# A change to a kernel

A Trainium2 kernel in Tile. Each change is traced through the code before it is run; then its result is given, and at the end why.

## The inputs

From the reference program:

~~~python
D_MODEL = 1024
BATCH = 1
SEQ = 512
DEPTH = 2
CTX_LEN = 256
GRID_W = 64
FOURIER_WIDTH = D_MODEL // 4
N_FOURIER_HEADS = 4
FOURIER_HEAD_DIM = FOURIER_WIDTH // N_FOURIER_HEADS
V_HEAD_DIM = 64
QK_NOPE_DIM = 64
QK_ROPE_DIM = 32
QK_HEAD_DIM = QK_NOPE_DIM + QK_ROPE_DIM
N_MLA_HEADS = (D_MODEL - FOURIER_WIDTH) // V_HEAD_DIM
MLA_WIDTH = N_MLA_HEADS * V_HEAD_DIM
Q_LORA_RANK = 384
KV_LORA_RANK = 128
MIX_WIDTH = FOURIER_WIDTH + MLA_WIDTH
IN_PROJ_WIDTH = FOURIER_WIDTH + Q_LORA_RANK + KV_LORA_RANK + QK_ROPE_DIM
D_FF = 2816
CONV_WIDTH = 3
ROPE_THETA = 10000.0
NORM_EPS = 1e-6
Q_BLOCK = 128
SOFTMAX_SCALE = QK_HEAD_DIM ** -0.5
N_MOD = 6
kernel_name = "hybrid_fourier_mla_convffn_dit"
_drawn_inputs = setup_inputs
def setup_inputs(seed: int = 0) -> dict:
    key = jax.random.key(seed)
    ks = jax.random.split(key, 24)
    f32 = jnp.float32
    def nrm(k, shape, scale):
        return jax.random.normal(k, shape, f32) * scale
    def gain(k, shape):
        return 1.0 + 0.02 * jax.random.normal(k, shape, f32)
    L, D = DEPTH, D_MODEL
    return {
        "x": jax.random.normal(ks[0], (BATCH, SEQ, D), f32),
        "c": jax.random.normal(ks[1], (BATCH, D), f32),
        "ctx": jax.random.normal(ks[2], (BATCH, CTX_LEN, D), f32),
        "c_ctx": jax.random.normal(ks[3], (D,), f32),
        "w_ada": nrm(ks[4], (L, D, N_MOD * D), 0.5 * D ** -0.5),
        "b_ada": nrm(ks[5], (L, N_MOD * D), 0.02),
        "g_mix": gain(ks[6], (L, D)),
        "w_in": nrm(ks[7], (L, D, IN_PROJ_WIDTH), D ** -0.5),
        "w_fourier": nrm(ks[8], (L, FOURIER_WIDTH, FOURIER_WIDTH), FOURIER_WIDTH ** -0.5),
        "b_fourier": nrm(ks[9], (L, FOURIER_WIDTH), 0.02),
        "g_q_a": gain(ks[10], (L, Q_LORA_RANK)),
        "w_q_b": nrm(ks[11], (L, Q_LORA_RANK, N_MLA_HEADS * QK_HEAD_DIM), Q_LORA_RANK ** -0.5),
        "g_kv_a": gain(ks[12], (L, KV_LORA_RANK)),
        "w_kv_b": nrm(ks[13], (L, KV_LORA_RANK, N_MLA_HEADS * (QK_NOPE_DIM + V_HEAD_DIM)), KV_LORA_RANK ** -0.5),
        "w_out": nrm(ks[14], (L, MIX_WIDTH, D), MIX_WIDTH ** -0.5),
        "g_ffn": gain(ks[15], (L, D)),
        "w_up": nrm(ks[16], (L, D, 2 * D_FF), D ** -0.5),
        "w_dw": nrm(ks[17], (L, CONV_WIDTH, 2 * D_FF), CONV_WIDTH ** -0.5),
        "b_dw": nrm(ks[18], (L, 2 * D_FF), 0.02),
        "w_down": nrm(ks[19], (L, D_FF, D), D_FF ** -0.5),
        "g_final": gain(ks[20], (D,)),
    }
def setup_inputs(seed=0):
    import zlib
    import numpy as np
    out = dict(_drawn_inputs(seed))
    spreads = {}
    factors = {'ctx': 4.223,
     'g_mix': 8.0,
     'b_fourier': 8.0,
     'g_q_a': 8.0,
     'g_kv_a': 8.0,
     'g_ffn': 6.201,
     'b_dw': 6.966,
     'g_final': 2.95}
    for name, (base, spread) in spreads.items():
        noise = np.random.default_rng([zlib.crc32(name.encode()), seed]).standard_normal(out[name].shape)
        drawn = base * np.exp(spread * noise) if base else spread * noise
        out[name] = __import__('jax').numpy.asarray(drawn.astype(out[name].dtype))
    for name, factor in factors.items():
        out[name] = (out[name] * factor).astype(out[name].dtype)
    return out
~~~

## The kernel

This version passes the check below.

~~~python
from contextlib import ExitStack
import numpy as np
import concourse.bass as bass
from concourse import mybir
from concourse.masks import make_identity
F32 = mybir.dt.float32
F32R = mybir.dt.float32r
AF = mybir.ActivationFunctionType
ALU = mybir.AluOpType
AX = mybir.AxisListType
DRAM = bass.MemoryType.DRAM
PSUM = bass.MemoryType.PSUM
P = 128
D = 1024
KD = D // P
NL, NC, NT = 512, 256, 768
DEPTH = 2
GRID_W = 64
FW = 256
HD = 64
ROPE = 32
QK = 96
NH = 12
NPAIR = NH // 2
QR = 384
D_FF = 2816
NFF = D_FF // P
EPS = 1e-6
SM_SCALE = float(QK ** -0.5)
THETA = 10000.0
LAT = (0, NL)
CTX = (NL, NT)
FULL = (0, NT)
V_BADA, V_GMIX, V_GFFN, V_GQ, V_GKV, V_BF = 0, 48, 56, 64, 67, 68
NVEC = 70
V_DW, V_BDW, NDW = 0, 132, 176
NF = 258
NFC = 130
def f(ap):
    return ap.bitcast(F32)
def bc(ap, n):
    return ap.unsqueeze(len(ap.shape)).to_broadcast(list(ap.shape) + [n])
class Emit:
    def __init__(self, ctx, tc, A):
        self.tc, self.nc, self.A = tc, tc.nc, A
        nc = self.nc
        e = ctx.enter_context
        self.cp = e(tc.tile_pool(name="cp", bufs=1))
        self.sb = e(tc.tile_pool(name="sb", bufs=1))
        self.ps = e(tc.tile_pool(name="ps", bufs=1, space=PSUM))
        self.dr = e(tc.tile_pool(name="dr", bufs=1, space=DRAM))
        self.uid = 0
    NB = 2
    def nm(self, s):
        self.uid += 1
        return f"{s}_{self.uid}"
    SLOTS = {"H": 16, "x": 8, "q": 8, "k": 8, "v": 6, "p": 9, "qs": 2, "wr": 3, "wh": 4, "wl": 4}
    def t(self, tag, dt=F32, shape=None):
        return self.sb.tile(shape or [P, NT], dt, name=self.nm(tag), tag=tag, bufs=self.SLOTS[tag])
    def big(self):
        return self.ps.tile([P, 1024], F32, name=self.nm("big"), tag="big", bufs=2)
    def sm(self):
        return self.ps.tile([P, 512], F32, name=self.nm("sm"), tag="sm", bufs=4)
    def weight(self, src, nk, m=P, heng="act", leng="dve", tags=("wh", "wl")):
        nc = self.nc
        raw = self.t("wr", F32, [P, nk, m])
        nc.sync.dma_start(out=raw, in_=src)
        step = max(1, 512 // m)
        parts = []
        for i, k0 in enumerate(range(0, nk, step)):
            k1 = min(nk, k0 + step)
            wh = self.t(tags[0], F32R, [P, k1 - k0, m])
            wl = self.t(tags[1], F32R, [P, k1 - k0, m])
            pick = lambda e: e if isinstance(e, str) else e[i % len(e)]
            self.split(wh, wl, raw[:, k0:k1, :], pick(heng), pick(leng))
            parts.append((wh, wl))
        return [(parts[k // step][0][:, k % step, :], parts[k // step][1][:, k % step, :]) for k in range(nk)]
    def split(self, h, l, x, heng="act", leng="dve"):
        nc = self.nc
        if heng == "act":
            nc.scalar.copy(out=h, in_=x)
        elif heng == "dve":
            nc.vector.tensor_copy(out=h, in_=x)
        else:
            nc.gpsimd.tensor_scalar(out=h, in0=x, scalar1=1.0, scalar2=1.0, op0=ALU.mult, op1=ALU.mult)
        eng = nc.vector if leng == "dve" else nc.gpsimd
        eng.tensor_tensor(out=l, in0=x, in1=f(h), op=ALU.subtract)
    def mm3(self, out, w, x, start, stop):
        mm = self.nc.tensor.matmul
        (wh, wl), (xh, xl) = w, x
        mm(out, wh, xh, start=start, stop=False)
        mm(out, wh, xl, start=False, stop=False)
        mm(out, wl, xh, start=False, stop=stop)
    def consts(self):
        nc, A = self.nc, self.A
        cp = self.cp
        self.cc = cp.tile([P, KD, 2], F32, name="cc")
        nc.sync.dma_start(out=self.cc, in_=A["c2"])
        self.sc = cp.tile([P, KD, 32], F32, name="sc")
        nc.vector.memset(self.sc, 0.0)
        nc.scalar.activation(out=self.sc[:, :, 0:2], in_=self.cc, func=AF.Silu)
        self.vec = []
        self.mod = []
        self.A1 = []
        self.A2 = []
        self.gq = []
        for l in range(DEPTH):
            self.vec.append(cp.tile([P, NVEC], F32, name=f"vec{l}"))
            self.mod.append(cp.tile([P, 48, 2], F32, name=f"mod{l}"))
            self.A1.append(cp.tile([P, KD, 2], F32, name=f"a1_{l}"))
            self.A2.append(cp.tile([P, KD, 2], F32, name=f"a2_{l}"))
            self.gq.append(cp.tile([P, 3], F32, name=f"gq{l}"))
        nc.sync.dma_start(out=self.vec[0], in_=A["vec"][0])
        self.ident = cp.tile([P, P], F32, name="ident")
        make_identity(nc, self.ident)
        self.ones = cp.tile([P, P], F32, name="ones")
        nc.vector.memset(self.ones, 1.0)
    def late_consts(self):
        nc, A, cp = self.nc, self.A, self.cp
        self.rope = cp.tile([P, 2, NL], F32, name="rope")
        self.tc.keep_in_program_order(nc.sync.dma_start(out=self.rope, in_=A["rope"]))
        nc.sync.dma_start(out=self.vec[1], in_=A["vec"][1])
        self.gfin = cp.tile([P, KD], F32, name="gfin")
        nc.sync.dma_start(out=self.gfin, in_=A["g_final"])
        for l in range(DEPTH):
            nc.vector.tensor_scalar(out=self.gq[l], in0=self.vec[l][:, V_GQ:V_GQ + 3], scalar1=SM_SCALE, scalar2=None, op0=ALU.mult)
    def ada(self, l, ch, tags):
        nc = self.nc
        ws = []
        for k in range(KD):
            w = self.t(tags[k % (len(tags) - 1)], F32, [P, 512])
            nc.sync.dma_start(out=w, in_=self.A["w_ada"][l, ch, k])
            ws.append(w)
        def run():
            acc = self.sm()
            for k in range(KD):
                g = k % 4
                nc.tensor.matmul(acc[32 * g:32 * g + 32, :], self.sc[:, k, :], ws[k], start=k < 4, stop=k >= 4)
            r = self.t(tags[-1], F32, [P, 512])
            nc.scalar.copy(out=r, in_=acc)
            return lambda: fin(r)
        def fin(r):
            tp = self.sm()
            for q in range(4):
                nc.tensor.transpose(out=tp[:, q * P:(q + 1) * P], in_=r[:, q * P:(q + 1) * P], identity=self.ident)
            c0 = 4 * ch
            m = self.mod[l][:, c0:c0 + 4, :]
            view = tp.rearrange("p (q j s) -> p q s j", q=4, j=4)[:, :, 0:2, :]
            nc.vector.tensor_reduce(out=m, in_=view, axis=AX.X, op=ALU.add)
            nc.vector.tensor_tensor(out=m, in0=m, in1=bc(self.vec[l][:, V_BADA + c0:V_BADA + c0 + 4], 2), op=ALU.add)
            if ch in (8, 9):
                a, v, o, w = self.A2[l], V_GFFN, 4 * (ch % 2), 4
            elif ch < 4:
                a, v, o, w = self.A1[l], V_GMIX, 2 * ch, 2
            else:
                return
            nc.vector.scalar_tensor_tensor(out=a[:, o:o + w, :], in0=m[:, :w, :], scalar=1.0, in1=bc(self.vec[l][:, v + o:v + o + w], 2), op0=ALU.add, op1=ALU.mult)
        return run
    def ada_rows(self):
        nc, A = self.nc, self.A
        cut = NT
        tiles = [(0, c) for c in range(40, 48)] + [(1, c) for c in range(48)]
        groups = [tiles[i:i + 3] for i in range(0, len(tiles), 3)]
        hold = {}
        def start():
            c0, c1, rest = (self.t("p") for _ in range(3))
            for s, c in enumerate((c0, c1)):
                nc.sync.dma_start(out=c, in_=A["c_row"][s:s + 1, :cut].to_broadcast([P, cut]))
                nc.sync.dma_start(out=rest[:, 256 * s:256 * s + 256], in_=A["c_row"][s:s + 1, cut:].to_broadcast([P, D - cut]))
            for c in (c0, c1, rest[:, :512]):
                nc.scalar.activation(out=c[:, :], in_=c[:, :], func=AF.Silu)
            hold["c"] = [(c0, rest[:, 0:256]), (c1, rest[:, 256:512])]
        def load(gi):
            n = len(groups[gi])
            ws = [self.t("p") for _ in range(n)]
            tail = self.t("p", F32, [P, 3, D - cut])
            nc.sync.dma_start(out=tail[:, :n, :], in_=A["w_ada_t"][gi, :, :n, cut:])
            for j in range(n):
                nc.sync.dma_start(out=ws[j], in_=A["w_ada_t"][gi, :, j, :cut])
            hold["w"] = [(ws[j], tail[:, j, :]) for j in range(n)]
        def dots(gi):
            n = len(groups[gi])
            part = self.sb.tile([P, 2, 3, 2], F32, name=self.nm("part"), tag="part", bufs=2)
            ws = hold.pop("w")
            junk = self.t("p")
            for j in range(n):
                for s in range(2):
                    for q in range(2):
                        w = ws[j][q]
                        nc.vector.scalar_tensor_tensor(out=junk[:, :w.shape[-1]], in0=w, scalar=1.0, in1=hold["c"][s][q], op0=ALU.mult, op1=ALU.mult, accum_out=part[:, q, j, s:s + 1])
            i = 0
            while i < n:
                l, c = groups[gi][i]
                m = len([g for g in groups[gi][i:] if g[0] == l])
                mod = self.mod[l][:, c:c + m, :]
                nc.vector.tensor_tensor(out=mod, in0=part[:, 0, i:i + m, :], in1=part[:, 1, i:i + m, :], op=ALU.add)
                nc.vector.tensor_tensor(out=mod, in0=mod, in1=bc(self.vec[l][:, V_BADA + c:V_BADA + c + m], 2), op=ALU.add)
                i += m
        def job(i):
            if i == 0:
                start()
            if i > 0:
                dots(i - 1)
            if i < len(groups):
                load(i)
            else:
                for a, c, v in ((self.A1[1], 8, V_GMIX), (self.A2[1], 32, V_GFFN)):
                    nc.vector.scalar_tensor_tensor(out=a, in0=self.mod[1][:, c:c + KD, :], scalar=1.0, in1=bc(self.vec[1][:, v:v + KD], 2), op0=ALU.add, op1=ALU.mult)
        return [lambda i=i: job(i) for i in range(len(groups) + 1)]
    def stat_begin(self, cnt):
        return {"acc": None, "n": 0, "cnt": cnt}
    def sq_add(self, st, xk):
        nc = self.nc
        sq = self.t("p")[:, :xk.shape[-1]]
        nc.scalar.activation(out=sq, in_=xk, func=AF.Square)
        eps = EPS * st["cnt"] / P
        if st["n"] == 0:
            st["acc"] = sq
        elif st["n"] == 1:
            nc.vector.scalar_tensor_tensor(out=sq, in0=st["acc"], scalar=eps, in1=sq, op0=ALU.add, op1=ALU.add)
            st["acc"] = sq
        else:
            nc.vector.tensor_tensor(out=st["acc"], in0=st["acc"], in1=sq, op=ALU.add)
        st["n"] += 1
    def stat_end(self, st):
        nc = self.nc
        acc, cnt = st["acc"], st["cnt"]
        n = acc.shape[-1]
        if st["n"] == 1:
            nc.vector.tensor_scalar(out=acc, in0=acc, scalar1=EPS * cnt / P, scalar2=None, op0=ALU.add)
        s = self.sm()[:, :n]
        nc.tensor.matmul(s, self.ones, acc, start=True, stop=True)
        y = self.t("p")[:, :n]
        u = self.t("p")[:, :n]
        nc.scalar.activation(out=y, in_=s, func=AF.Ln, scale=1.0 / cnt)
        nc.scalar.activation(out=y, in_=y, func=AF.Exp, scale=-0.5)
        nc.scalar.activation(out=u, in_=y, func=AF.Square)
        nc.vector.scalar_tensor_tensor(out=u, in0=s, scalar=-0.5 / cnt, in1=u, op0=ALU.mult, op1=ALU.mult)
        nc.vector.scalar_tensor_tensor(out=y, in0=u, scalar=1.5, in1=y, op0=ALU.add, op1=ALU.mult)
        return y
    def norm_apply(self, x, rstd, seg, a, b, s, H):
        nc = self.nc
        lo, hi = seg
        n = hi - lo
        for k in range(KD):
            v = self.t("qs")[:, :n]
            nc.vector.scalar_tensor_tensor(out=v, in0=x[k][:, lo:hi], scalar=a[:, k, s:s + 1], in1=rstd, op0=ALU.mult, op1=ALU.mult)
            h, l = H[k]
            nc.scalar.activation(out=h[:, lo:hi], in_=v, func=AF.Identity, bias=b[:, k, s:s + 1])
            nc.vector.scalar_tensor_tensor(out=l[:, lo:hi], in0=v, scalar=b[:, k, s:s + 1], in1=f(h)[:, lo:hi], op0=ALU.add, op1=ALU.subtract)
    def affine(self, x, k0, k1, s, seg, H):
        nc = self.nc
        lo, hi = seg
        for k in range(k0, k1):
            h, l = H[k]
            c = 4 * (k // 2) + 2 + k % 2
            a, b = self.A1[0][:, k, s:s + 1], self.mod[0][:, c, s:s + 1]
            xk = x[k][:, lo:hi]
            nc.scalar.activation(out=h[:, lo:hi], in_=xk, func=AF.Identity, scale=a, bias=b)
            eng = nc.vector if k % 2 == 0 else nc.gpsimd
            eng.tensor_scalar(out=xk, in0=xk, scalar1=a, scalar2=b, op0=ALU.mult, op1=ALU.add)
            nc.vector.tensor_tensor(out=l[:, lo:hi], in0=xk, in1=f(h)[:, lo:hi], op=ALU.subtract)
    def norm_x(self, x, seg):
        lo, hi = seg
        st = self.stat_begin(D)
        for k in range(KD):
            self.sq_add(st, x[k][:, lo:hi])
        return self.stat_end(st)
    def hl(self, tag):
        return self.t(tag, F32R), self.t(tag, F32R)
    def xs(self, p, lo, hi):
        return p[0][:, lo:hi], p[1][:, lo:hi]
    def group(self, names, l):
        accs = {}
        for n in names:
            segs = [LAT] if l == 1 and n[0] in "qf" else [LAT, CTX]
            if n not in ("q1", "f0") or len(names) == 2:
                b = self.big()
                accs[n] = [(b[:, lo:hi], lo, hi) for lo, hi in segs], [(b[:, :segs[-1][1]], 0, segs[-1][1])]
            else:
                pc = [(self.sm()[:, :hi - lo], lo, hi) for lo, hi in segs]
                accs[n] = pc, pc
        return accs
    def feed(self, accs, ws, H, ks, segs=(LAT, CTX)):
        for k in ks:
            for n in accs:
                for acc, lo, hi in accs[n][0]:
                    if (lo, hi) in segs:
                        self.mm3(acc, ws[n][k], self.xs(H[k], lo, hi), k == 0, k == KD - 1)
    def w_in(self, l, H, pre, fillers, begun):
        nc, A = self.nc, self.A
        idx = {"kv": 0, "q0": 1, "q1": 2, "q2": 3, "f0": 4, "f1": 5}
        groups = [("kv", "q0"), ("q1",), ("q2",), ("kr",), ("f0",), ("f1",)] if l == 0 else [("q0", "q1"), ("q2",), ("kv",), ("kr",), ("f0", "f1")]
        raws, U, out = {}, [], {}
        for names in groups:
            if names[0] in begun:
                accs = {n: begun[n] for n in names}
            else:
                accs = self.group(names, l)
                ws = {n: pre.get(n) or (self.weight(A["w_in"][l, idx[n]], KD, heng="pool") if n in idx else self.w_rope(l)) for n in names}
                self.feed(accs, ws, H, range(KD))
            for n in names:
                if n[0] == "f":
                    h, lw = self.hl("v")
                    for a, lo, hi in accs[n][1]:
                        nc.scalar.copy(out=h[:, lo:hi], in_=a)
                        nc.vector.tensor_tensor(out=lw[:, lo:hi], in0=a, in1=f(h)[:, lo:hi], op=ALU.subtract)
                    U.append((h, lw))
                else:
                    r = raws[n] = self.t("p")
                    for a, lo, hi in accs[n][1]:
                        nc.scalar.copy(out=r[:, lo:hi], in_=a)
            if "kv" in names:
                out["ckv"] = self.lowrank_norm([raws["kv"]], self.vec[l][:, V_GKV:V_GKV + 1], P, [LAT, CTX])[0]
            if fillers:
                fillers.pop(0)()
            if "q2" in names:
                out["cq"] = self.lowrank_norm([raws["q0"], raws["q1"], raws["q2"]], self.gq[l], QR, [LAT] if l == 1 else [LAT, CTX])
            if names[0] == "q2":
                out["cs"] = self.dft_c()
                out["tabs"] = self.dft_tabs(0, "q", "k")
        out["U"], out["kr"] = U, raws["kr"]
        return out
    def w_rope(self, l):
        nc = self.nc
        raw = self.t("wr", F32, [P, KD, 1, ROPE])
        nc.sync.dma_start(out=raw, in_=self.A["w_rope"][l].unsqueeze(2))
        parts = []
        for k0 in (0, 4):
            wh, wl = (self.t(t, F32R, [P, 4, 4, ROPE]) for t in ("wh", "wl"))
            src = raw[:, k0:k0 + 4]
            for r in range(4):
                nc.gpsimd.tensor_scalar(out=wh[:, :, r:r + 1, :], in0=src, scalar1=1.0, scalar2=1.0, op0=ALU.mult, op1=ALU.mult)
                nc.gpsimd.tensor_tensor(out=wl[:, :, r:r + 1, :], in0=src, in1=f(wh)[:, :, r:r + 1, :], op=ALU.subtract)
            parts.append([w.rearrange("p k r m -> p k (r m)") for w in (wh, wl)])
        return [(parts[k // 4][0][:, k % 4, :], parts[k // 4][1][:, k % 4, :]) for k in range(KD)]
    def lowrank_norm(self, raws, g, cnt, segs):
        nc = self.nc
        outs = [self.hl("x") for _ in raws]
        for lo, hi in segs:
            st = self.stat_begin(cnt)
            for r in raws:
                self.sq_add(st, r[:, lo:hi])
            y = self.stat_end(st)
            for i, r in enumerate(raws):
                h, l = outs[i]
                nc.vector.scalar_tensor_tensor(out=r[:, lo:hi], in0=r[:, lo:hi], scalar=g[:, i:i + 1], in1=y, op0=ALU.mult, op1=ALU.mult)
                nc.scalar.copy(out=h[:, lo:hi], in_=r[:, lo:hi])
                nc.vector.tensor_tensor(out=l[:, lo:hi], in0=r[:, lo:hi], in1=f(h)[:, lo:hi], op=ALU.subtract)
        return outs
    def rot(self, raw):
        nc = self.nc
        sh = self.t("p")
        nc.vector.stream_shuffle(out=sh[:, :NL], in_=raw[:, :NL], mask=[(i + 16) % 32 for i in range(32)])
        nc.vector.tensor_tensor(out=sh[:, :NL], in0=sh[:, :NL], in1=self.rope[:, 1, :], op=ALU.mult)
        nc.gpsimd.tensor_tensor(out=raw[:, :NL], in0=raw[:, :NL], in1=self.rope[:, 0, :], op=ALU.mult)
        nc.vector.tensor_tensor(out=raw[:, :NL], in0=raw[:, :NL], in1=sh[:, :NL], op=ALU.add)
    def dft_c(self):
        raw, h, l = self.t("qs", F32, [P, 256]), self.t("v", F32R, [P, 256]), self.t("v", F32R, [P, 256])
        self.nc.sync.dma_start(out=raw, in_=self.A["dft_c"])
        self.split(h, l, raw)
        return h, l
    def dft_tabs(self, s, th, tl):
        src = self.A["dft_x"] if s else self.A["dft_l"]
        n, half = src.shape[0], src.shape[-1]
        tabs = []
        for i in range(n):
            raw = self.t("qs", F32, [P, 2, half])
            self.nc.sync.dma_start(out=raw, in_=src[i])
            h, l = self.t(th, F32R, [P, 2, half]), self.t(tl, F32R, [P, 2, half])
            self.split(h, l, raw)
            tabs.append((h, l))
        return tabs
    def fourier(self, l, o, segs, mix):
        nc, A = self.nc, self.A
        cs = o["cs"]
        wf = [self.weight(A["w_four"][l, m], 2) for m in range(2)]
        fT = [self.hl("p") for _ in range(2)]
        for lo, hi in segs:
            n = hi - lo
            tt = n // P
            half = n // 2 + 2
            tabs = o["tabs"] if lo == 0 else self.dft_tabs(1, "H", "H")
            AB = []
            for i in range(tt):
                ps = self.sm()
                for kt in range(2):
                    self.mm3(ps[:, kt * 256:(kt + 1) * 256], self.xs(o["U"][kt], lo + i * P, lo + (i + 1) * P), (cs[0], cs[1]), True, True)
                h, lw = self.t("H", F32R, [P, 512]), self.t("H", F32R, [P, 512])
                nc.scalar.copy(out=h, in_=ps)
                nc.vector.tensor_tensor(out=lw, in0=ps, in1=f(h), op=ALU.subtract)
                AB.append((h, lw))
            for kt in range(2):
                ev, od = self.sm(), self.sm()
                for part, acc in ((0, ev), (1, od)):
                    c0 = kt * 256 + part * P
                    for i in range(tt):
                        self.mm3(acc[:, :half], self.xs(AB[i], c0, c0 + P), (tabs[i][0][:, part, :], tabs[i][1][:, part, :]), i == 0, i == tt - 1)
                hf = n // 2
                raw = self.t("p")[:, :n]
                od_s = self.t("p")[:, :half]
                nc.scalar.copy(out=od_s, in_=od[:, :half])
                nc.vector.tensor_tensor(out=raw[:, 0:hf + 1], in0=ev[:, 0:hf + 1], in1=od_s[:, 0:hf + 1], op=ALU.add)
                nc.vector.tensor_tensor(out=raw[:, n - 1:hf:-1], in0=ev[:, 1:hf], in1=od_s[:, 1:hf], op=ALU.subtract)
                h, lw = fT[kt]
                self.split(h[:, lo:hi], lw[:, lo:hi], raw)
        for m in range(2):
            w = wf[m]
            b = self.big()
            for lo, hi in segs:
                for k in range(2):
                    self.mm3(b[:, lo:hi], w[k], self.xs(fT[k], lo, hi), k == 0, k == 1)
            hi = segs[-1][1]
            h, lw = mix[m]
            bias = self.vec[l][:, V_BF + m:V_BF + m + 1]
            nc.scalar.activation(out=h[:, :hi], in_=b[:, :hi], func=AF.Identity, bias=bias)
            nc.vector.scalar_tensor_tensor(out=lw[:, :hi], in0=b[:, :hi], scalar=bias, in1=f(h)[:, :hi], op0=ALU.add, op1=ALU.subtract)
    def attention(self, l, o, segs, mix, fillers):
        nc, A = self.nc, self.A
        nq = segs[-1][1]
        ckv, cq = o["ckv"], o["cq"]
        K = {}
        kr = o["kr"]
        self.rot(kr)
        krs = self.hl("p")
        self.split(krs[0], krs[1], kr)
        rope_at = [64, 32, 96, 0]
        rows = [slice(0, QK), slice(0, P), slice(0, P), slice(0, P)]
        Q = {}
        def fresh(c):
            K[c], Q[c] = self.hl("k"), self.hl("q")
            r = slice(64, 128) if c % 2 == 0 else slice(0, 64)
            for dst, src in zip(K[c], krs):
                nc.gpsimd.tensor_scalar(out=dst[r, :], in0=f(src)[r, :], scalar1=1.0, scalar2=1.0, op0=ALU.mult, op1=ALU.mult)
            if c:
                r = slice(rope_at[c] ^ 32, (rope_at[c] ^ 32) + 32)
                o = rope_at[c]
                zero = self.ident[r, o:o + 32].unsqueeze(1).to_broadcast([32, nq // 32, 32])
                for dst in Q[c]:
                    nc.gpsimd.tensor_scalar(out=dst[r, :nq].rearrange("p (a b) -> p a b", b=32), in0=zero, scalar1=1.0, scalar2=1.0, op0=ALU.mult, op1=ALU.mult)
        def heads(w, xin, dst, cuts):
            for lo, hi in cuts:
                acc = self.sm()[:, :hi - lo]
                for k in range(len(xin)):
                    self.mm3(acc, w[k], self.xs(xin[k], lo, hi), k == 0, k == len(xin) - 1)
                for j in range(2):
                    h, lw = dst[j]
                    r = slice(64 * j, 64 * j + 64)
                    nc.scalar.copy(out=h[r, lo:hi], in_=acc[r])
                    nc.vector.tensor_tensor(out=lw[r, lo:hi], in0=acc[r], in1=f(h)[r, lo:hi], op=ALU.subtract)
        ropeq = {}
        def project(p):
            c = 2 * (p % 2)
            if p < 2:
                fresh(c), fresh(c + 1)
            heads(self.weight(A["w_k"][l, p], 1, leng="pool"), [ckv], (K[c], K[c + 1]), (LAT, CTX))
            if p % 2 == 0:
                w = self.weight(A["w_q"][l, NPAIR + p // 2], 3, leng="pool")
                raw = ropeq["t"] = self.t("wr", F32, [P, NT])
                for lo, hi in segs:
                    acc = self.sm()[:, :hi - lo]
                    for k in range(3):
                        self.mm3(acc, w[k], self.xs(cq[k], lo, hi), k == 0, k == 2)
                    nc.scalar.copy(out=raw[:, lo:hi], in_=acc)
                self.rot(raw)
            heads(self.weight(A["w_q"][l, p], 3, leng="pool"), cq, (Q[c], Q[c + 1]), segs)
            for j in range(2):
                r = slice(rope_at[c + j], rope_at[c + j] + 32)
                h, lw = Q[c + j]
                self.split(h[r, :nq], lw[r, :nq], ropeq["t"][r, :nq], "pool", "pool")
        def scores(p, qt):
            q0 = qt * P
            Pn = []
            k0, nk = (0, NT) if q0 < NL else (NL, NC)
            for j in range(2):
                c = 2 * (p % 2) + j
                r = rows[c]
                (kh, kl), (qh, ql) = K[c], Q[c]
                if nk == NT:
                    b = self.big()
                    ranges = ((0, 512), (512, 768))
                else:
                    b = self.sm()
                    ranges = ((0, 256),)
                for lo, hi in ranges:
                    self.mm3(b[:, lo:hi], (qh[r, q0:q0 + P], ql[r, q0:q0 + P]), (kh[r, k0 + lo:k0 + hi], kl[r, k0 + lo:k0 + hi]), True, True)
                st = self.sb.tile([P, 4], F32, name=self.nm("st"), tag="st", bufs=6)
                nc.vector.tensor_reduce(out=st[:, 0:1], in_=b[:, :nk], axis=AX.X, op=ALU.max, negate=True)
                e = self.t("p")
                nc.scalar.activation(out=e[:, :nk], in_=b[:, :nk], func=AF.Exp, bias=st[:, 0:1], accum_out=st[:, 1:2])
                nc.vector.reciprocal(out=st[:, 2:3], in_=st[:, 1:2])
                nc.gpsimd.tensor_scalar(out=e[:, :nk], in0=e[:, :nk], scalar1=st[:, 2:3], scalar2=1.0, op0=ALU.mult, op1=ALU.mult)
                Pn.append(e)
            return p, qt, Pn, k0 // P, nk // P
        PT = {}
        def av(u):
            p, qt, Pn, t0, nt = u
            c = (qt % 2) * P
            if c == 0:
                for j in range(2):
                    PT[j] = [self.t("p" if j else "qs", F32, [P, 3, 2 * P]) for _ in range(0, nt, 3)]
            for j in range(2):
                for g, i0 in enumerate(range(0, nt, 3)):
                    n = min(nt, i0 + 3) - i0
                    tp = self.sm()[:, :n * P].rearrange("p (i q) -> p i q", q=P)
                    for i in range(n):
                        nc.tensor.transpose(out=tp[:, i, :], in_=Pn[j][:, (i0 + i) * P:(i0 + i + 1) * P], identity=self.ident)
                    eng = nc.scalar.copy if g == 0 else nc.vector.tensor_copy
                    eng(out=PT[j][g][:, :n, c:c + P], in_=tp)
            if c == 0:
                return
            acc = self.sm()[:, :2 * P]
            for i in range(nt):
                for j in range(2):
                    hd = (2 * p + j) * HD
                    nc.tensor.matmul(acc[64 * j:64 * j + 64], V[t0 + i][:, hd:hd + HD], PT[j][i // 3][:, i % 3, :], start=i == 0, stop=i == nt - 1)
            h, lw = mix[2 + p]
            q = slice((qt - 1) * P, (qt + 1) * P)
            nc.scalar.copy(out=h[:, q], in_=acc)
            nc.vector.tensor_tensor(out=lw[:, q], in0=acc, in1=f(h)[:, q], op=ALU.subtract)
        project(0)
        self.fourier(l, o, segs, mix)
        wv = [self.weight(A["w_v"][l, i], 1, 384)[0] for i in range(2)]
        V = []
        for tt in range(NT // P):
            v = self.t("v")
            for i in range(2):
                acc = self.sm()[:, :384]
                self.mm3(acc, self.xs(ckv, tt * P, tt * P + P), wv[i], True, True)
                (nc.scalar.copy if i == 0 else nc.vector.tensor_copy)(out=v[:, i * 384:i * 384 + 384], in_=acc)
            V.append(v)
        pend = []
        nqt = nq // P
        for p in range(NPAIR):
            mix[2 + p] = self.hl("H")
            for qt in range(nqt):
                u = scores(p, qt)
                if qt == 1 and p + 1 < NPAIR:
                    project(p + 1)
                if len(pend) >= 2:
                    av(pend.pop(0))
                pend.append(u)
                if fillers:
                    fillers.pop(0)()
        while pend:
            av(pend.pop(0))
    def load_x(self, segs, srcs):
        x = [self.t("x") for _ in range(KD)]
        for k in range(KD):
            for (lo, hi), src in zip(segs, srcs):
                self.nc.sync.dma_start(out=x[k][:, lo:hi], in_=src[:, k, :])
        return x
    def ln_exp(self):
        self.tc.keep_in_program_order(self.nc.scalar.preload_act_table_set("natural_log_exp_and_others"))
    def strm(self, lo):
        return 0 if lo < NL else 1
    def project_x(self, load, nk, src, gate, x, segs, done):
        nc = self.nc
        st = [self.stat_begin(D) for _ in segs] if done else None
        nb = self.NB
        order = [(m, (0, 1)) for m in range(nb)]
        order += [(m, (0,)) for m in range(nb, 8)] + [(m, (1,)) for m in range(7, nb - 1, -1)]
        if not done:
            order = [(m, tuple(range(len(segs)))) for m in range(KD)]
        ws = {}
        late = []
        def flush():
            while late:
                s, xm = late.pop(0)
                self.sq_add(st[s], xm)
                if st[s]["n"] == KD:
                    done(s, self.stat_end(st[s]))
        for m, ss in order:
            if m not in ws:
                ws = {**{a: b for a, b in ws.items() if a == m - 1}, m: load(m, ("v", "v") if done and m < 6 and ss == (1,) and m % 2 else ("wh", "wl"))}
            for s in ss:
                lo, hi = segs[s]
                acc = self.sm()[:, :hi - lo]
                for k in range(nk):
                    self.mm3(acc, ws[m][k], self.xs(src(k), lo, hi), k == 0, k == nk - 1)
                xm = x[m][:, lo:hi]
                c = self.strm(lo)
                nc.vector.scalar_tensor_tensor(out=xm, in0=acc, scalar=gate[:, m, c:c + 1], in1=xm, op0=ALU.mult, op1=ALU.add)
                if done:
                    flush()
                    late.append((s, xm))
        flush()
    def w_out(self, l, mix, x, segs, done):
        load = lambda m, tags: self.weight(self.A["w_out"][l, m], KD, leng=("dve", "pool"), tags=tags)
        self.project_x(load, KD, lambda k: mix[k], self.mod[l][:, 16:24, :], x, segs, done)
    def pre_up(self, l):
        return {i: [self.weight(self.A["w_up"][l, i, gv], KD, heng="pool", leng="pool", tags=("q", "k")) for gv in range(2)] for i in range(2)}
    def ffn(self, l, x, H, segs, fillers, pre, done):
        nc = self.nc
        vec = self.sb.tile([P, NDW], F32, name=self.nm("dw"), tag="dw", bufs=1)
        nc.sync.dma_start(out=vec, in_=self.A["dw"][l])
        gt = self.mod[l][:, 40:48, :]
        streams = [LAT, CTX] if segs[-1][1] == NT else [LAT]
        nt = segs[-1][1]
        G = {}
        groups = [(0, 7), (7, 14), (14, 22)]
        def up(i, pre):
            ys, bs = [], []
            ws = pre or [self.weight(self.A["w_up"][l, i, gv], KD) for gv in range(2)]
            for gv in range(2):
                if i % 2 == 0:
                    b = self.big()
                    bs.append({s: b[:, s[0]:s[1]] for s in streams})
                else:
                    bs.append({s: self.sm()[:, :s[1] - s[0]] for s in streams})
            loops = [(gv, k) for k in range(KD) for gv in range(2)] if i == 0 else [(gv, k) for gv in range(2) for k in range(KD)]
            def mms(gv, k, sg):
                s = streams[self.strm(sg[0])]
                self.mm3(bs[gv][s][:, sg[0] - s[0]:sg[1] - s[0]], ws[gv][k], self.xs(H[k], *sg), k == 0, k == KD - 1)
            if pre:
                for sg in segs:
                    for gv, k in loops:
                        mms(gv, k, sg)
            else:
                for gv in range(2):
                    for sg in segs:
                        for k in range(KD):
                            mms(gv, k, sg)
            for gv in range(2):
                ft = gv * NFF + i
                y = self.t("v")
                dw = lambda t: vec[:, V_DW + t * 44 + ft:V_DW + t * 44 + ft + 1]
                for s in streams:
                    s0, s1 = s
                    b = bs[gv][s]
                    n = s1 - s0
                    ys_ = y[:, s0:s1]
                    nc.scalar.activation(out=ys_, in_=b, func=AF.Identity, bias=vec[:, V_BDW + ft:V_BDW + ft + 1], scale=dw(1))
                    nc.vector.scalar_tensor_tensor(out=ys_[:, 1:n], in0=b[:, 0:n - 1], scalar=dw(0), in1=ys_[:, 1:n], op0=ALU.mult, op1=ALU.add)
                    nc.vector.scalar_tensor_tensor(out=ys_[:, 0:n - 1], in0=b[:, 1:n], scalar=dw(2), in1=ys_[:, 0:n - 1], op0=ALU.mult, op1=ALU.add)
                if gv == 0:
                    nc.scalar.activation(out=y[:, :nt], in_=y[:, :nt], func=AF.Silu)
                ys.append(y)
            nc.vector.tensor_tensor(out=ys[1][:, :nt], in0=ys[0][:, :nt], in1=ys[1][:, :nt], op=ALU.mult)
            h, lw = self.t("q", F32R), self.t("k", F32R)
            self.split(h[:, :nt], lw[:, :nt], ys[1][:, :nt])
            G[i] = (h, lw)
        def down(g0, g1, last):
            load = lambda m, tags: self.weight(self.A["w_down"][l, m, :, g0:g1, :], g1 - g0, leng=("dve", "pool") if last else "dve", tags=tags)
            self.project_x(load, g1 - g0, lambda k: G[g0 + k], gt, x, segs if last or len(streams) == 2 else [LAT], done if last else None)
        nxt = 0
        for gi, (g0, g1) in enumerate(groups):
            lastg = gi == len(groups) - 1
            while nxt < min(NFF, g1 + (0 if lastg else 1)):
                up(nxt, pre.get(nxt))
                nxt += 1
                if fillers:
                    fillers.pop(0)()
            if lastg:
                while fillers:
                    fillers.pop(0)()
                self.ln_exp()
                down(g0, g1, True)
                return
            down(g0, g1, False)
    def program(self):
        nc, A = self.nc, self.A
        self.consts()
        x = [self.t("x") for _ in range(KD)]
        idx = {"kv": 0, "q0": 1, "q1": 2, "q2": 3}
        def begin(s, seg, src):
            lo, hi = seg
            for k in range(KD):
                nc.sync.dma_start(out=x[k][:, lo:hi], in_=src[:, k, :])
            rstd = self.norm_x(x, seg)
            for k in range(KD):
                eng = nc.gpsimd if k % 4 == 3 else nc.vector
                eng.tensor_tensor(out=x[k][:, lo:hi], in0=x[k][:, lo:hi], in1=rstd, op=ALU.mult)
        self.ln_exp()
        begin(0, LAT, A["xT"])
        H = [self.hl("H") for _ in range(KD)]
        first = ("kv", "q0")
        runs = [self.ada(0, 0, "qkv")]
        pre = {n: self.weight(A["w_in"][0, idx[n]], KD, leng="pool") for n in first}
        runs.append(self.ada(0, 1, "qkv"))
        begun = self.group(first, 0)
        for i in range(2):
            ks = range(2 * i, 2 * i + 2)
            runs[i]()()
            self.affine(x, ks[0], ks[-1] + 1, 0, LAT, H)
            self.feed(begun, pre, H, ks, [LAT])
        pre["q1"] = self.weight(A["w_in"][0, idx["q1"]], KD, heng="pool", tags=("v", "qs"))
        more = self.group(("q1",), 0)
        self.feed(more, pre, H, range(4), [LAT])
        begun.update(more)
        begin(1, CTX, A["ctxT"])
        self.affine(x, 0, 4, 1, CTX, H)
        self.feed(begun, pre, H, range(4), [CTX])
        runs = [self.ada(0, 2, "qkv"), self.ada(0, 3, "qkv")]
        for i in range(2):
            ks = range(4 + 2 * i, 6 + 2 * i)
            runs[i]()()
            for c, seg in enumerate((LAT, CTX)):
                self.affine(x, ks[0], ks[-1] + 1, c, seg, H)
            self.feed(begun, pre, H, ks)
        self.late_consts()
        spill = None
        for l in range(DEPTH):
            first = l == 0
            segs = [LAT, CTX] if first else [LAT]
            fl = self.ada_jobs(0, range(4, 8), "qkq") if first else []
            o = self.w_in(l, H, pre, fl, begun if first else {})
            while fl:
                fl.pop(0)()
            mix = {m: self.hl("H") for m in range(2)}
            fl = self.ada_jobs(0, range(8, 10), "HH") if first else []
            self.attention(l, o, segs, mix, fl)
            x = self.load_x(segs, [A["xT"], A["ctxT"]] if first else [spill])
            fsegs = segs if first else [(0, 256), (256, 512)]
            pre = self.pre_up(l)
            def normed(s, rstd):
                self.norm_apply(x, rstd, fsegs[s], self.A2[l], self.mod[l][:, 24:32, :], s if first else 0, mix)
            self.w_out(l, mix, x, fsegs, normed)
            nxt = {}
            def next_layer(s, rstd):
                if s == 0:
                    nxt["H"] = [self.hl("H") for _ in range(KD)]
                self.norm_apply(x, rstd, fsegs[s], self.A1[1], self.mod[1][:, 0:8, :], s, nxt["H"])
                if s == 0:
                    nxt["spill"] = self.dr.tile([P, KD, NL], F32, name="spill")
                    for k in range(KD):
                        nc.sync.dma_start(out=nxt["spill"][:, k, :], in_=x[k][:, :NL])
            def final(s, rstd):
                lo, hi = fsegs[s]
                for k in range(KD):
                    y = self.t("p")[:, :hi - lo]
                    nc.vector.scalar_tensor_tensor(out=y, in0=x[k][:, lo:hi], scalar=self.gfin[:, k:k + 1], in1=rstd, op0=ALU.mult, op1=ALU.mult)
                    nc.sync.dma_start(out=A["out"][:, k, lo:hi], in_=y)
            fl = self.ada_rows() if first else []
            self.ffn(l, x, mix, fsegs, fl, pre, next_layer if first else final)
            if first:
                H, pre, spill = nxt["H"], {}, nxt["spill"]
    def ada_jobs(self, l, chunks, tags):
        hold = {}
        def job(c):
            fin = hold.pop("fin", None)
            if fin:
                fin()
            run = hold.pop("run", None)
            if run:
                hold["fin"] = run()
            if c is not None:
                hold["run"] = self.ada(l, c, tags)
        return [lambda c=c: job(c) for c in list(chunks) + [None, None]]
def dft_tables(n):
    half = n // 2 + 2
    i = np.arange(n)[:, None] * np.arange(half)[None, :]
    ang = 2.0 * np.pi * (i % n) / n
    sc = 1.0 / np.sqrt(n)
    t = np.stack([np.cos(ang) * sc, np.sin(ang) * sc], axis=1)
    t[:, :, n // 2 + 1:] = 0.0
    return t.astype(np.float32).reshape(n // P, P, 2, half)
def shape_constants():
    k = np.arange(HD)
    ang = 2.0 * np.pi * ((k[:, None] * k[None, :]) % HD) / HD
    c = np.zeros((P, 256), np.float64)
    for g in range(2):
        s = slice(64 * g, 64 * g + 64)
        c[s, 64 * g:64 * g + 64] = np.cos(ang) / np.sqrt(HD)
        c[s, 128 + 64 * g:192 + 64 * g] = -np.sin(ang) / np.sqrt(HD)
    rows = NL // GRID_W
    nf = ROPE // 4
    inv = np.float32(THETA) ** (-np.arange(nf, dtype=np.float32) / np.float32(nf))
    r = np.repeat(np.arange(rows, dtype=np.float32), GRID_W)
    q = np.tile(np.arange(GRID_W, dtype=np.float32), rows)
    a = np.concatenate([r[:, None] * inv, q[:, None] * inv], axis=-1).astype(np.float32)
    cos, sin = np.cos(a.astype(np.float64)).T, np.sin(a.astype(np.float64)).T
    rope = np.stack([np.concatenate([cos, cos]), np.concatenate([-sin, sin])], axis=1)
    rope = np.tile(rope, (4, 1, 1)).astype(np.float32)
    return {
        "dft_l": dft_tables(NL),
        "dft_x": dft_tables(NC),
        "dft_c": c.astype(np.float32),
        "rope": np.ascontiguousarray(rope),
    }
def mtiles(w, k):
    n = w.shape[-1] // P
    return w.reshape(DEPTH, k, P, n, P).transpose(0, 3, 2, 1, 4)
def feat(v):
    return v.reshape(-1, P).T
def layout(i):
    i = {k: np.asarray(v) for k, v in i.items()}
    a = shape_constants()
    a["xT"] = i["x"][0].reshape(NL, KD, P).transpose(2, 1, 0)
    a["ctxT"] = i["ctx"][0].reshape(NC, KD, P).transpose(2, 1, 0)
    a["c2"] = np.stack([feat(i["c"][0]), feat(i["c_ctx"])], axis=-1)
    perm = [t for k in range(0, KD, 2) for t in (KD + k, KD + k + 1, k, k + 1)]
    w = i["w_ada"][0].reshape(D, 48, P)[:, perm + list(range(2 * KD, 40))]
    a["w_ada"] = w.reshape(1, KD, P, 10, 512).transpose(0, 3, 1, 2, 4)
    cols = np.concatenate([i["w_ada"][0][:, 40 * P:], i["w_ada"][1]], axis=1)
    cols = np.concatenate([cols, cols[:, -P:]], axis=1)
    a["w_ada_t"] = cols.reshape(D, -1, 3, P).transpose(1, 3, 2, 0)
    a["c_row"] = np.concatenate([i["c"], i["c_ctx"][None]], axis=0)
    order = [perm + list(range(2 * KD, 48)), list(range(48))]
    a["vec"] = np.stack([np.concatenate([
        feat(i["b_ada"][l])[:, order[l]], feat(i["g_mix"][l]), feat(i["g_ffn"][l]), feat(i["g_q_a"][l]),
        feat(i["g_kv_a"][l]), feat(i["b_fourier"][l])], axis=1) for l in range(DEPTH)])
    a["dw"] = np.stack([np.concatenate([feat(i["w_dw"][l]), feat(i["b_dw"][l])], axis=1) for l in range(DEPTH)])
    w = i["w_in"]
    a["w_in"] = mtiles(np.concatenate([w[..., 640:768], w[..., 256:640], w[..., 0:256]], axis=-1), KD)
    a["w_rope"] = w[..., 768:800].reshape(DEPTH, KD, P, ROPE).transpose(0, 2, 1, 3)
    q = i["w_q_b"].reshape(DEPTH, QR, NH, QK)
    order = [4 * g + h for g in range(NH // 4) for h in (3, 1, 0, 2)]
    q = np.concatenate([q[..., :64].reshape(DEPTH, QR, 768), q[:, :, order, 64:].reshape(DEPTH, QR, 384)], axis=-1)
    a["w_q"] = mtiles(q, 3)
    kv = i["w_kv_b"].reshape(DEPTH, P, NH, 128)
    a["w_k"] = kv[..., :64].reshape(DEPTH, P, NPAIR, P).transpose(0, 2, 1, 3)
    a["w_v"] = kv[..., 64:].reshape(DEPTH, P, 2, 384).transpose(0, 2, 1, 3)
    a["w_four"] = mtiles(i["w_fourier"], 2)
    a["w_out"] = mtiles(i["w_out"], KD)
    a["w_up"] = mtiles(i["w_up"], KD).reshape(DEPTH, 2, NFF, P, KD, P).transpose(0, 2, 1, 3, 4, 5)
    a["w_down"] = mtiles(i["w_down"], NFF)
    a["g_final"] = feat(i["g_final"])
    return {k: np.ascontiguousarray(v) for k, v in a.items()}
def kernel(**inputs):
    import concourse.bacc as bacc
    import concourse.tile as tile
    from concourse.bass_utils import run_bass_kernel_spmd
    arrays = layout(inputs)
    nc = bacc.Bacc("TRN2", target_bir_lowering=False, num_devices=1)
    A = {}
    for name, v in arrays.items():
        A[name] = nc.dram_tensor(f"in_{name}", v.shape, mybir.dt.from_np(v.dtype), kind="ExternalInput").ap()
    A["out"] = nc.dram_tensor("out_0", (P, KD, NL), F32, kind="ExternalOutput").ap()
    with tile.TileContext(nc, schedule_with_timeline_sim=True) as tc, ExitStack() as ctx:
        Emit(ctx, tc, A).program()
    r = run_bass_kernel_spmd(nc, [{f"in_{k}": v for k, v in arrays.items()}], core_ids=[0])
    o = r.results[0]["out_0"]
    return np.ascontiguousarray(o.transpose(2, 1, 0).reshape(1, NL, D))
~~~

## The check

Each version is built for the chip and then run in the instruction-level simulator with its race detector on. The run must end, and the outputs must be finite and agree with the reference within bounds. A version can fail by a data race, a semaphore race, a deadlock, NaN or inf, wrong values, a read of memory that it has not written, or a refusal by the build. The simulator fills memory that was never written with NaN and refuses most reads of bytes that still belong to an earlier tile. Tile gives a tile its slot at its first write; tiles of one tag take their slots in the order in which the code first writes them, while other ready work may be reordered; a deadlock over slots is found when the kernel is built.

## Change 1, to the kernel above

~~~diff
--- before.py
+++ after.py
@@ -187,7 +187,8 @@
                 for s in range(2):
                     for q in range(2):
                         w = ws[j][q]
-                        nc.vector.scalar_tensor_tensor(out=junk[:, :w.shape[-1]], in0=w, scalar=1.0, in1=hold["c"][s][q], op0=ALU.mult, op1=ALU.mult, accum_out=part[:, q, j, s:s + 1])
+                        dot = nc.vector.scalar_tensor_tensor(out=junk[:, :w.shape[-1]], in0=w, scalar=1.0, in1=hold["c"][s][q], op0=ALU.mult, op1=ALU.mult, accum_out=part[:, q, j, s:s + 1])
+                        self.tc.keep_in_program_order(dot)
             i = 0
             while i < n:
                 l, c = groups[gi][i]
@@ -519,6 +520,7 @@
             nc.scalar.copy(out=h[:, q], in_=acc)
             nc.vector.tensor_tensor(out=lw[:, q], in0=acc, in1=f(h)[:, q], op=ALU.subtract)
         project(0)
+        ahead = [scores(0, qt) for qt in range(1)]
         self.fourier(l, o, segs, mix)
         wv = [self.weight(A["w_v"][l, i], 1, 384)[0] for i in range(2)]
         V = []
@@ -534,7 +536,7 @@
         for p in range(NPAIR):
             mix[2 + p] = self.hl("H")
             for qt in range(nqt):
-                u = scores(p, qt)
+                u = ahead.pop(0) if ahead else scores(p, qt)
                 if qt == 1 and p + 1 < NPAIR:
                     project(p + 1)
                 if len(pend) >= 2:
@@ -554,7 +556,7 @@
         self.tc.keep_in_program_order(self.nc.scalar.preload_act_table_set("natural_log_exp_and_others"))
     def strm(self, lo):
         return 0 if lo < NL else 1
-    def project_x(self, load, nk, src, gate, x, segs, done):
+    def project_x(self, load, nk, src, gate, x, segs, done, tick=lambda m: None):
         nc = self.nc
         st = [self.stat_begin(D) for _ in segs] if done else None
         nb = self.NB
@@ -573,9 +575,10 @@
         for m, ss in order:
             if m not in ws:
                 ws = {**{a: b for a, b in ws.items() if a == m - 1}, m: load(m, ("v", "v") if done and m < 6 and ss == (1,) and m % 2 else ("wh", "wl"))}
+            wide = self.big() if m == 0 and done else None
             for s in ss:
                 lo, hi = segs[s]
-                acc = self.sm()[:, :hi - lo]
+                acc = wide[:, lo:hi] if wide is not None else self.sm()[:, :hi - lo]
                 for k in range(nk):
                     self.mm3(acc, ws[m][k], self.xs(src(k), lo, hi), k == 0, k == nk - 1)
                 xm = x[m][:, lo:hi]
@@ -584,6 +587,7 @@
                 if done:
                     flush()
                     late.append((s, xm))
+            tick(m)
         flush()
     def w_out(self, l, mix, x, segs, done):
         load = lambda m, tags: self.weight(self.A["w_out"][l, m], KD, leng=("dve", "pool"), tags=tags)
@@ -618,7 +622,7 @@
                         mms(gv, k, sg)
             else:
                 for gv in range(2):
-                    for sg in segs:
+                    for sg in streams:
                         for k in range(KD):
                             mms(gv, k, sg)
             for gv in range(2):
@@ -642,15 +646,17 @@
             G[i] = (h, lw)
         def down(g0, g1, last):
             load = lambda m, tags: self.weight(self.A["w_down"][l, m, :, g0:g1, :], g1 - g0, leng=("dve", "pool") if last else "dve", tags=tags)
-            self.project_x(load, g1 - g0, lambda k: G[g0 + k], gt, x, segs if last or len(streams) == 2 else [LAT], done if last else None)
+            self.project_x(load, g1 - g0, lambda k: G[g0 + k], gt, x, segs if last or len(streams) == 2 else [LAT], done if last else None, lambda m: tick(m in (2, 5)))
+        def tick(due):
+            if due and fillers:
+                fillers.pop(0)()
         nxt = 0
         for gi, (g0, g1) in enumerate(groups):
             lastg = gi == len(groups) - 1
             while nxt < min(NFF, g1 + (0 if lastg else 1)):
                 up(nxt, pre.get(nxt))
                 nxt += 1
-                if fillers:
-                    fillers.pop(0)()
+                tick(nxt % 4)
             if lastg:
                 while fillers:
                     fillers.pop(0)()
@@ -727,10 +733,12 @@
                         nc.sync.dma_start(out=nxt["spill"][:, k, :], in_=x[k][:, :NL])
             def final(s, rstd):
                 lo, hi = fsegs[s]
-                for k in range(KD):
-                    y = self.t("p")[:, :hi - lo]
-                    nc.vector.scalar_tensor_tensor(out=y, in0=x[k][:, lo:hi], scalar=self.gfin[:, k:k + 1], in1=rstd, op0=ALU.mult, op1=ALU.mult)
-                    nc.sync.dma_start(out=A["out"][:, k, lo:hi], in_=y)
+                for k in range(0, KD, 2):
+                    y = self.t("p")[:, :2 * (hi - lo)].rearrange("p (j n) -> p j n", j=2)
+                    for j in range(2):
+                        eng = nc.gpsimd if s and k + j in (1, 3, 5) else nc.vector
+                        eng.scalar_tensor_tensor(out=y[:, j, :], in0=x[k + j][:, lo:hi], scalar=self.gfin[:, k + j:k + j + 1], in1=rstd, op0=ALU.mult, op1=ALU.mult)
+                    nc.sync.dma_start(out=A["out"][:, k:k + 2, lo:hi], in_=y)
             fl = self.ada_rows() if first else []
             self.ffn(l, x, mix, fsegs, fl, pre, next_layer if first else final)
             if first:
~~~

### Trace

1. The hunks in order.
 - `dots`: each DVE dot is named `dot` and passed to `keep_in_program_order`. Tags `p`, `part`.
 - `attention`: `ahead = [scores(0, qt) for qt in range(1)]` moves one scores unit ahead of `fourier`. Tags `big` (2), `st` (6), `p` (9).
 - The p/qt loop takes that unit from `ahead`.
 - `project_x`: new `tick` argument, and for m == 0 with `done` one `big` tile replaces two `sm` tiles. PSUM.
 - `up`: the path without `pre` loops over `streams` instead of `segs`.
 - `down` and `tick`: fillers now run at m 2 and 5 and when `nxt % 4` is nonzero.
 - `final`: two k share one `p` tile and one DMA; three products move to GpSimd.

2. `dots`. Operands and destinations are unchanged. Could the pinning close a cycle? Dot group gi reads `ws` loaded by job gi, issued before `dots(gi)` in job gi+1, and `c` from `start()` in job 0. Live `p` slots in code order: c0, c1, rest (3), three ws and a tail (4), junk (1) = 8 of 9. The next `load` waits only for dots already written above it. Program order is feasible here, so holding the dots to it adds no backward edge.

3. `ahead`, data. `scores(0, 0)` reads `K[0]`, `K[1]`, `Q[0]`, `Q[1]`. `project(0)` writes them just above: `fresh(0)`, `fresh(1)`, the K heads over LAT and CTX, the Q heads, then the rope rows. V is read only by `av`, which still comes after V. The unit is popped at p = 0, qt = 0, where it was formerly made, and `ahead` is empty afterwards. Every row has a writer.

4. `ahead`, slots of `p`. Live when `fourier` begins in layer 0: `krs` 2 (read again by `fresh(2)` and `fresh(3)` in `project(1)`) and two e tiles, held until `av` of that unit. That is 4.
 - LAT, kt 0: `od_s`, `raw` make 6; then `fT[0]` h and l make 8 at most.
 - LAT, kt 1: 4 + `fT[0]` 2 + `od_s` + `raw` = 8. `od_s` ends at the two combines, so `fT[1]` h and l bring the total to 9. It fits.
 - CTX, kt 0: krs 2 + e 2 + fT 4 = 8, `od_s` is the 9th, and `raw` needs a 10th. `raw` is first written by the op that reads `od_s`, so `od_s` cannot leave first.

 Before the change this sum was 8. Followed in strict program order, the code would stop here.

5. Can anything in step 4 be released by later work? The e tiles cannot: `av` needs V, whose `v` slots are held by U (4) and `cs` (2) until `fourier` is through with them. `krs` is different. Its remaining readers are `dst[r, :]` copies on GpSimd into `K[2]`, `Q[2]`, `K[3]`, `Q[3]`, needing `k` and `q` slots but no `p` slot and no scores result. At that time `k` holds `K[0]`, `K[1]` (4) and the LAT `tabs` low parts (4) = 8; `q` likewise. The tabs' last reads are the LAT kt 1 matmuls, which step 4 shows can complete. Then 4 slots are free on each of `k` and `q`, and the next tiles of those tags in code order are exactly `K[2]`, `K[3]`, `Q[2]`, `Q[3]`. Order within a tag is fixed but other ready work may be reordered, so these GpSimd copies can run while `raw` waits. `krs` then frees 2 slots: fT 4 + e 2 + `od_s` + `raw` = 8 of 9. The wait is not circular, though it depends on the scheduler reaching past the blocked `raw`.

6. Does something else stand between? The CTX part of `fourier` issues no GpSimd instruction, its splits being ACT and DVE. `scores(0, 1)` precedes `project(1)` and asks for `p`, yet `fresh` reads none of its results. `H` in CTX: AB of LAT 8, tabs 4, AB of CTX 4 = 16 at worst, as before. Layer 1 has only LAT, so its peak is the 9 of step 4. `big`: the two scores tiles end at their max and exp, before `fourier` needs one. `st` has 6 slots.

7. Later in the loop, at p = 0, qt = 1: e 4 plus `krs` at most 2. In layer 1, at p = 1, qt = 1: e 6, PT j = 1 holds 2, `sh` 1 = 9, the same as before the change.

8. `wide`. In `order` with `done`, m == 0 appears once, with ss = (0, 1). Layer 0: columns 0:512 fill bank 0 and 512:768 lie in bank 1. Layer 1: 0:256 and 256:512 share bank 0. Does the second `start` spoil the first sum? The first segment runs all k to `stop` before the second starts; the Trainium skill's PSUM page says the first matmul's flag clears bits over the bank and leaves data. DVE's read of segment 0 against PE writes of segment 1 is a same-bank pair within one tile, which Tile serializes. A `big` slot is available: those of attention or `up` end at their evacuation.

9. `up` with `streams`. Layer 0: streams equal fsegs. Layer 1: sg = (0, 512), `s = streams[0]`, accumulator columns 0:512, one bank, N = 512. H holds both halves from `normed`. `pre` still uses segs. The sums are the same.

10. Fillers. Tiles 8 + 48 = 56, groups 19, jobs 20. `tick` is bound before the first `down` call. First up loop: nxt 1..8, ticks at all but 4 and 8: 6, so jobs 0..5. The gate chunks 40..47 are groups 0..2, finished by job 3, before `down(0, 7)`. Then 2 in `down`, 6 for nxt 9..15, 2 in `down`, 5 for nxt 17, 18, 19, 21, 22: 21 ≥ 20. The draining `while` remains before the last `down`, so `A1[1]`, `A2[1]` and `mod[1]` are written before `next_layer` and layer 1. Apart from the fillers, no `p` tile is used inside a non-final `project_x`.

11. `final`. hi - lo = 256, so y takes 512 of 768 columns as [P, 2, 256]; the DMA target `[:, k:k + 2, lo:hi]` has the same shape. k = 0, 2, 4, 6 cover all eight. GpSimd takes k + j = 1, 3, 5 for s = 1: x, gfin, rstd and y are all SBUF (rstd is the `p` tile returned by `stat_end`), so no PSUM operand reaches GpSimd. Both engines write separate j halves and the DMA waits for both through the tile. Whether that engine accepts `scalar_tensor_tensor`, the Trainium skill does not say; it describes elementwise two-input work there as slow but possible.

12. Weighing. No step gives a certain fault. The riskiest new access is the pair of e tiles kept over `fourier`, where ten `p` tiles meet nine slots; the line that closes it is the `fresh` copy `in0=f(src)[r, :]`, which can run once the LAT tables leave `k` and `q` and so gives back `krs`. The residual risks are a build deadlock there, then a refusal of the GpSimd op. The forecast is that the version passes.

Verdict before the run: it passes the check (chance of passing: 73 in 100).

### Result

The version was refused by the build.

~~~text
ValueError: I-15666: Engine Pool is invalid for TensorScalarPtr instruction. Must be DVE. A scalar_tensor_tensor runs only on the Vector engine (DVE), and the compiler refuses the program. Use nc.vector.scalar_tensor_tensor
  line 649, in down: self.project_x(load, g1 - g0, lambda k: G[g0 + k], gt, x, segs if last or len(streams) == 2 else [LAT], done if last else None, lambda m: tick(m in (2, 5)))
  line 591, in project_x: flush()
  line 574, in flush: done(s, self.stat_end(st[s]))
  line 740, in final: eng.scalar_tensor_tensor(out=y[:, j, :], in0=x[k + j][:, lo:hi], scalar=self.gfin[:, k + j:k + j + 1], in1=rstd, op0=ALU.mult, op1=ALU.mult)
~~~

## Trying a fix

The message says that the Pool engine, reached through `nc.gpsimd`, cannot run `scalar_tensor_tensor`, which only DVE takes. Line 740 in `final` calls it through `eng`, and change 1 made `eng` equal `nc.gpsimd` when `s` is 1 and `k + j` is 1, 3 or 5. With s = 0 every product stays on DVE, so the refusal falls in the second segment of layer 1, at k = 0, j = 1. Step 11 left exactly this open. Every other printed `scalar_tensor_tensor` is on `nc.vector`. A repair that keeps the offload has to form `x * gfin * rstd` on GpSimd with accepted instructions. `scores` already runs `tensor_scalar` there with a per-partition scalar, and `begin` runs `tensor_tensor`. Using that pair in `final` keeps the three products off DVE, whereas setting `eng` to `nc.vector` would undo the offload.

~~~diff
--- before.py
+++ after.py
@@ -737,6 +737,10 @@
                     y = self.t("p")[:, :2 * (hi - lo)].rearrange("p (j n) -> p j n", j=2)
                     for j in range(2):
-                        eng = nc.gpsimd if s and k + j in (1, 3, 5) else nc.vector
-                        eng.scalar_tensor_tensor(out=y[:, j, :], in0=x[k + j][:, lo:hi], scalar=self.gfin[:, k + j:k + j + 1], in1=rstd, op0=ALU.mult, op1=ALU.mult)
+                        row, xk, g = y[:, j, :], x[k + j][:, lo:hi], self.gfin[:, k + j:k + j + 1]
+                        if s and k + j in (1, 3, 5):
+                            nc.gpsimd.tensor_scalar(out=row, in0=xk, scalar1=g, scalar2=1.0, op0=ALU.mult, op1=ALU.mult)
+                            nc.gpsimd.tensor_tensor(out=row, in0=row, in1=rstd, op=ALU.mult)
+                        else:
+                            nc.vector.scalar_tensor_tensor(out=row, in0=xk, scalar=g, in1=rstd, op0=ALU.mult, op1=ALU.mult)
                     nc.sync.dma_start(out=A["out"][:, k:k + 2, lo:hi], in_=y)
             fl = self.ada_rows() if first else []
~~~

Both GpSimd instructions appear in the passing kernel in the same form, and all their operands lie in SBUF. The second multiplies `row` in place after the first, an order that Tile keeps. No tile or slot is added, and the product differs at most in rounding. The remaining risk was hidden by this refusal: slots are settled later, and the ten `p` tiles of `fourier` over nine slots need the `krs` copies to run early. That wait looks open rather than circular, so a pass is likelier. Chance of passing: 73 in 100.

The patched version passed the check.

The run confirms that the pair `tensor_scalar` and `tensor_tensor` is accepted on GpSimd, that the results stay within bounds, and that no deadlock was hidden behind the refusal; the patched version was not run on a chip. The patch cures the fault for the check and adds no order beyond the pair's own. It gives up the single fused instruction for three products. Keeping all eight on `nc.vector` would also be legal, without the offload.

## Why change 1 failed

The rule that decides the case is that legality belongs to the operation and its engine together: a fused `scalar_tensor_tensor` is DVE's alone, whatever memory its operands lie in. It comes from the build's message. Before the change these lines were protected because `final` named `nc.vector` directly, so no choice of engine reached the instruction.

On a chip. The build refuses this version, so no program exists and nothing reaches a chip.

The trace in hindsight. Step 11 went wrong. It checked that the operands lie in SBUF and left open whether GpSimd takes the instruction, and step 12 still forecast a pass. Step 12 did list "a refusal of the GpSimd op", but below a deadlock.

The kernel gave a hint: its printed GpSimd arithmetic uses only `tensor_scalar` and `tensor_tensor`, every `scalar_tensor_tensor` is on `nc.vector`, and `affine` alternates engines only for a `tensor_scalar`. That is a pattern, not proof.

The possible deadlock of steps 4 and 5 is not borne out: the patched version keeps `ahead` and builds. Whether the release of `krs` is what saved it, no run shows. Step 5 has two slips that do not bear on the refusal. The copies of `krs` go into `K[2]` and `K[3]` only, while the rows of `Q[2]` and `Q[3]` that `fresh` writes come from `zero`. The reason given for the e tiles is also wrong: `av` reads them in its transposes into `tp`, which take no V, and V enters only in the matmuls after them.

To carry over. When a change moves an instruction to another engine, check that the engine accepts that very operation as well as its operands' memory; here `scalar_tensor_tensor` is accepted on the Vector engine only.
